# A change to a kernel

A Trainium2 kernel in Tile. Each change is traced through the code before it is run; then its result is given, and at the end why.

## The inputs

From the reference program:

~~~python
D_MODEL = 1024
BATCH = 1
SEQ = 512
DEPTH = 1
D_RNN = D_MODEL
RNN_BLOCKS = 8
RNN_BLOCK_W = D_RNN // RNN_BLOCKS
CONV_RNN = 4
RG_LRU_C = 8.0
DIFF_HEADS = 4
DIFF_HEAD_DIM = 64
DIFF_QK = DIFF_HEADS * 2 * DIFF_HEAD_DIM
DIFF_WIDTH = DIFF_HEADS * 2 * DIFF_HEAD_DIM
FOX_HEADS = 8
FOX_HEAD_DIM = 64
FOX_WIDTH = FOX_HEADS * FOX_HEAD_DIM
N_BUCKETS = 32
MAX_EXACT = N_BUCKETS // 2
MAX_DISTANCE = 128
Q_BLOCK = 128
D_FF = ((8 * D_MODEL // 3 + 127) // 128) * 128
CONV_FFN = 3
N_BRANCH = 3
EPS = 1e-6
IN_WIDTHS = (D_RNN, D_RNN, DIFF_QK, DIFF_QK, DIFF_WIDTH, FOX_WIDTH, FOX_WIDTH, FOX_WIDTH, FOX_HEADS, N_BRANCH * D_MODEL)
N_IN = int(sum(IN_WIDTHS))
IN_SPLITS = tuple(int(v) for v in np.cumsum(IN_WIDTHS)[:-1])
kernel_name = "hybrid_rglru_diffattn_fox_gated_trunk"
~~~

The reference program's inputs, by name, type and shape:

~~~text
x: float32 [1, 512, 1024]
norm1_g: float32 [1, 1024]
w_in: float32 [1, 1024, 8200]
rnn_conv_w: float32 [1, 4, 1024]
rnn_conv_b: float32 [1, 1024]
rg_w_r: float32 [1, 8, 128, 128]
rg_b_r: float32 [1, 1024]
rg_w_i: float32 [1, 8, 128, 128]
rg_b_i: float32 [1, 1024]
rg_a: float32 [1, 1024]
diff_lq1: float32 [1, 64]
diff_lk1: float32 [1, 64]
diff_lq2: float32 [1, 64]
diff_lk2: float32 [1, 64]
diff_subln_g: float32 [1, 128]
rel_bias: float32 [32, 4]
fox_b_f: float32 [1, 8]
gate_b: float32 [1, 3, 1024]
w_br_rnn: float32 [1, 1024, 1024]
w_br_diff: float32 [1, 512, 1024]
w_br_fox: float32 [1, 512, 1024]
w_out: float32 [1, 1024, 1024]
norm2_g: float32 [1, 1024]
ffn_up: float32 [1, 1024, 5632]
ffn_conv_w: float32 [1, 3, 5632]
ffn_conv_b: float32 [1, 5632]
ffn_down: float32 [1, 2816, 1024]
final_g: float32 [1024]
~~~

## The kernel

This version passes the check below. Parts that the changes do not touch are left out, as marked.

~~~python
from contextlib import ExitStack
import numpy as np
import concourse.bass as bass
import concourse.tile as tile
from concourse import bacc, mybir
from concourse.bass_utils import run_bass_kernel_spmd
from concourse.masks import make_identity
F32 = mybir.dt.float32
F32R = mybir.dt.float32r
AF = mybir.ActivationFunctionType
ALU = mybir.AluOpType
ADD, SUB, MUL, MAX = ALU.add, ALU.subtract, ALU.mult, ALU.max
S = 512
D = 1024
KD = D // 128
NT = S // 128
DFF = 2816
# ... lines 18 to 23 stand in the diff
COLS = [("g1", 8), ("cw", 32), ("cb", 8), ("br", 8), ("bi", 8), ("ra", 8), ("gb", 24),
        ("g2", 8), ("fw", 132), ("fb", 44), ("sg", 1)]
COFF = {}
_o = 0
for _n, _w in COLS:
    COFF[_n] = _o
    _o += _w
NCOL = _o
ROFF = {"fbf": 0, "lam": 8}
NROW = 264
T_XR, T_GR, T_DQ, T_DK, T_FQ, T_FK, T_GT = 0, 8, 16, 20, 24, 28, 32
def build(ctx, tc, A, out):
# ... lines 36 to 49 stand in the diff
        return psa.tile([128, 512], F32, name=name, tag="at")
    def small(shape, name):
        return sm.tile(shape, F32, name=name, tag=name)
    def mm(ps, a, b, start, stop):
        PE.matmul(ps, a, b, start=start, stop=stop)
    def mm3(ps, pairs):
        n = len(pairs) * 3
        j = 0
        for (ah, al, bh, bl) in pairs:
            for (a, b) in ((al, bh), (ah, bl), (ah, bh)):
                mm(ps, a, b, j == 0, j == n - 1)
                j += 1
    def load_w(ap, n):
        raw = wpool.tile([128, 1056], F32, name="wr", tag="wr")
        hi = wpool.tile([128, 1056], F32R, name="wh", tag="wh", bufs=2)
        lo = wpool.tile([128, 1056], F32R, name="wl", tag="wl", bufs=2)
        nc.sync.dma_start(raw[:, :n], ap)
# ... lines 67 to 90 stand in the diff
        V.tensor_scalar(den, y, 2.0, None, op0=ADD)
        V.reciprocal(den, den)
        z = small(shape, name + "z")
        V.tensor_mul(z, y, den)
        z2 = small(shape, name + "q")
        V.tensor_mul(z2, z, z)
        p = small(shape, name + "p")
        V.tensor_scalar(p, z2, 2.0 / 15, 2.0 / 13, op0=MUL, op1=ADD)
        for c in (11, 9, 7, 5, 3, 1):
            V.tensor_mul(p, p, z2)
            V.tensor_scalar(p, p, 2.0 / c, None, op0=ADD)
        V.tensor_mul(dst, p, z)
    cols = const.tile([128, NCOL], F32, name="cols")
    SC.dma_start(cols, A["cols"])
    rows = const.tile([128, NROW], F32, name="rows")
    def col(n, j, w=1):
        return cols[:, COFF[n] + j:COFF[n] + j + w]
    xraw = [pg("xraw") for _ in range(KD)]
    for k in range(KD):
        nc.sync.dma_start(xraw[k], A["xT"][:, k, :])
    xh, xl = [], []
    for k in range(KD):
        h = pg("xh", F32R)
        l = pg("xl", F32R)
        SC.activation(h, xraw[k], AF.Copy, scale=col("g1", k))
        V.scalar_tensor_tensor(l, xraw[k], col("g1", k), h, op0=MUL, op1=SUB)
        xh.append(h)
        xl.append(l)
    ss1 = const.tile([128, 2, NT], F32, name="ss1")
    for t in range(NT):
        for hf in range(2):
            xt = pg("xt")
            SC.dma_start(xt, A["x"][128 * t:128 * (t + 1), 512 * hf:512 * (hf + 1)])
            SC.activation(xt, xt, AF.Square, accum_out=ss1[:, hf, t:t + 1])
    ssum = small([128, NT], "ssum")
    V.tensor_add(ssum, ss1[:, 0, :], ss1[:, 1, :])
    rs1c = rsqrt_col(ssum, NT, "rs1", 1.0 / D)
    rs1 = const.tile([128, NT], F32, name="rs1")
    V.tensor_copy(rs1, rs1c)
    ident = const.tile([128, 128], F32, name="ident")
    make_identity(nc, ident)
# ... lines 132 to 135 left out
    mask = const.tile([128, 128], F32, name="mask")
    SC.dma_start(mask, A["mask"])
    flip = const.tile([128, 128], F32, name="flip")
    SC.dma_start(flip, A["flip"])
    SC.dma_start(rows, A["rows"].partition_broadcast(128))
# ... lines 141 to 145 left out
    V.tensor_copy(rsx.rearrange("p (t c) -> p t c", t=NT), rs1.unsqueeze(2).broadcast_to([128, NT, 128]))
    rsb = const.tile([128, 512], F32, name="rsb")
    psr = abank("psr")
    for t in range(NT):
        PE.transpose(psr[:, 128 * t:128 * (t + 1)], rsx[:, 128 * t:128 * (t + 1)], ident)
    SC.copy(rsb, psr)
    bps = abank("bps")
    PE.matmul(bps[0:4, :], relb, oh, start=True, stop=True)
# ... lines 154 to 156 left out
    V.memset(bneg, NEG)
    bdr = dram.tile([4, 640], F32, name="bdr")
    SC.dma_start(bdr[:, 0:512], bsb)
    SC.dma_start(bdr[:, 512:640], bneg)
    slabs = []
    dvh = [None] * NT
    dvl = [None] * NT
    fv = [[None, None] for _ in range(NT)]
    flog = const.tile([128, NT, 8], F32, name="flog")
    def vchunk(ap, ntile, kper, n, evac):
        pst = [bank("psv") for _ in range(NT)]
        for w in range(ntile):
            hi, lo = load_w(ap[w], kper * n)
            for kk in range(kper):
                k = w * kper + kk
                wh = hi[:, kk * n:(kk + 1) * n]
                wl = lo[:, kk * n:(kk + 1) * n]
                for t in range(NT):
                    ts_ = slice(128 * t, 128 * (t + 1))
                    for j, (a, b) in enumerate(((xl[k], wh), (xh[k], wl), (xh[k], wh))):
# ... lines 177 to 182 stand in the diff
        SC.activation(h, ps, AF.Copy, scale=rs1[:, t:t + 1])
        V.scalar_tensor_tensor(l, ps, rs1[:, t:t + 1], h, op0=MUL, op1=SUB)
        dvh[t], dvl[t] = h, l
    def ev_fv(g):
        def ev(t, ps):
            p = pg("fv", F32R)
            pv = p.rearrange("p (u x d) -> p u x d", u=2, x=4)
            src = ps[:, 0:256].rearrange("p (u x d) -> p u x d", u=2, x=2)
            for x in range(2):
                h = pv[:, :, 3 * x, :]
                l = pv[:, :, 1 + x, :]
# ... lines 194 to 206 stand in the diff
        hk = pg("hk")
        SC.dma_start(hk, bass.AP(base.tensor, base.offset, [[1, 128], [1, 512]]))
        pb = abank("psj")
        PE.matmul(pb, flip, hk, start=True, stop=True)
        SC.copy(tl, pb)
        slabs.append(tl)
    lamw = rows[:, ROFF["lam"]:ROFF["lam"] + 256].rearrange("p (a b) -> p a b", a=4)
    lamp = pg("lamp")[:, 0:128].rearrange("p (a b) -> p a b", a=2)
    V.tensor_mul(lamp, lamw[:, 0::2, :], lamw[:, 1::2, :])
    lams = small([128, 2], "lams")
    V.tensor_reduce(lams, lamp, axis=mybir.AxisListType.X, op=ADD)
    lame = small([128, 2], "lame")
    SC.activation(lame, lams, AF.Exp)
# ... lines 220 to 246 stand in the diff
    rex = small([128, 8], "rex")
    SC.activation(rex, rab, AF.Exp, scale=-1.0)
    sp = const.tile([128, 8], F32, name="sp")
    log1p_exp_neg(sp, rex, [128, 8], "ra")
    rmx = small([128, 8], "rmx")
    V.tensor_scalar(rmx, ra, -1.0, 0.0, op0=MUL, op1=MAX)
    V.tensor_add(sp, sp, rmx)
    sp4 = const.tile([128, 8], F32, name="sp4")
    nsp4 = const.tile([128, 8], F32, name="nsp4")
    V.tensor_scalar(sp4, sp, 4.0, None, op0=MUL)
    V.tensor_scalar(nsp4, sp, -4.0, None, op0=MUL)
    hb = const.tile([128, 40], F32, name="hb")
    V.tensor_scalar(hb[:, 0:16], cols[:, COFF["br"]:COFF["br"] + 16], 0.5, None, op0=MUL)
    V.tensor_scalar(hb[:, 16:40], col("gb", 0, 24), 0.5, None, op0=MUL)
    sg8 = const.tile([128, 1], F32, name="sg8")
# ... lines 262 to 267 stand in the diff
        mm3(ps, [(hi[:, 128 * k:128 * (k + 1)], lo[:, 128 * k:128 * (k + 1)], xh[k], xl[k]) for k in range(KD)])
        return ps
# ... lines 270 to 299 stand in the diff
        qk[key, "k"] = (kd, kl)
    def scores(key, m, i):
        qs = qk[key, "q"]
        kd, kl = qk[key, "k"]
        n = 128 * (i + 1)
        a = slice(64 * m, 64 * (m + 1))
        ps = abank("pss")
        mm(ps[:, :n], qs[m][a, 128 * i:n], kl[a, :n], True, False)
        mm(ps[:, :n], qs[m][:, 128 * i:n], kd[m][:, :n], False, True)
        return ps
    def transposed(ws, j):
# ... lines 311 to 318 stand in the diff
    def diff_head(h, res):
        ws = []
        for i in range(NT):
            n = 128 * (i + 1)
            p = []
            nm = small([128, 2], "nm")
            mx = small([128, 2], "mx")
# ... lines 326 to 332 stand in the diff
            V.tensor_scalar(nm, mx, -1.0, None, op0=MUL)
            for m in range(2):
                SC.activation(p[m][:, :n], p[m][:, :n], AF.Exp, bias=nm[:, m:m + 1], accum_out=sm_[:, m:m + 1])
            rc = small([128, 2], "rc")
            V.reciprocal(rc, sm_)
            V.tensor_mul(rc[:, 1:2], rc[:, 1:2], nlam)
            V.tensor_scalar(p[0][:, :n], p[0][:, :n], rc[:, 0:1], None, op0=MUL)
# ... lines 340 to 369 stand in the diff
        V.tensor_mul(v, v, y)
# ... lines 371 to 436 stand in the diff
        xs = pg("xs")
        V.tensor_mul(xs, psx, rsb)
        xc = pg("xc")
        SC.activation(xc, xs, AF.Identity, scale=col("cw", 3 * 8 + c), bias=col("cb", c))
        for j in (2, 1, 0):
            s = 3 - j
            V.scalar_tensor_tensor(xc[:, s:], xs[:, :512 - s], col("cw", j * 8 + c), xc[:, s:], op0=MUL, op1=ADD)
        ch = pg("ch", F32R)
        cl = pg("cl", F32R)
        SC.copy(ch, xc)
        G.tensor_sub(cl, xc, ch)
        st[c] = [rh, rl, xc, ch, cl]
    def rnn_g(c):
        psg = proj(T_GR + c, "psg")
        gr = pg("gr")
        V.tensor_mul(gr, psg, rsb)
        q = pg("gq")
        SC.activation(q, gr, AF.Square)
        V.tensor_scalar(q, q, GELU_A, 1.0, op0=MUL, op1=ADD)
        G.tensor_mul(q, q, gr)
        SC.activation(q, q, AF.Tanh, scale=GELU_C)
        V.scalar_tensor_tensor(gr, q, 1.0, gr, op0=ADD, op1=MUL)
        rh, rl, xc, ch, cl = st[c]
        pr = abank("psg1")
        mm3(pr, [(rh[:, 0:128], rl[:, 0:128], ch, cl)])
        pi = abank("psg2")
        mm3(pi, [(rh[:, 128:256], rl[:, 128:256], ch, cl)])
        t = pg("tr")
        SC.activation(t, pr, AF.Tanh, scale=0.5, bias=hb[:, c:c + 1])
        ti = pg("ti")
        SC.activation(ti, pi, AF.Tanh, scale=0.5, bias=hb[:, 8 + c:9 + c])
        a = pg("a")
        SC.activation(a, t, AF.Exp, scale=nsp4[:, c:c + 1], bias=nsp4[:, c:c + 1])
        SC.activation(t, t, AF.Tanh, scale=sp4[:, c:c + 1], bias=sp4[:, c:c + 1])
        a2 = pg("a2")
        SC.activation(a2, a, AF.Square)
        V.scalar_tensor_tensor(a2, a2, 1.0, t, op0=ADD, op1=MUL)
        V.scalar_tensor_tensor(xc, ti, 1.0, xc, op0=ADD, op1=MUL)
        st[c] = (a, a2, xc, gr)
    def rnn_end(cs):
        for c in cs:
            a, a2, xc, gr = st[c]
            SC.activation(a2, a2, AF.Sqrt, scale=0.25)
        for c in cs:
            a, a2, xc, gr = st[c]
            G.tensor_mul(xc, xc, a2)
# ... lines 483 to 493 stand in the diff
    brw = {}
    def gate(b, c):
        ps = proj(T_GT + 8 * b + c, "psgt")
        z = pg("z")
        V.tensor_mul(z, ps, rsb)
        SC.activation(z, z, AF.Tanh, scale=0.5, bias=hb[:, 16 + 8 * b + c:17 + 8 * b + c])
        gz[b, c] = z
    def prod(b, c):
        if b == 0:
            bh, bl = load_w(A["br_r"][c], 1024)
            ys, n = yr, 8
        else:
            bh, bl = load_w(A["br_d" if b == 1 else "br_f"][c], 512)
            ys, n = (yd, 4) if b == 1 else (yf, 4)
        ps = bank("psbr")
        mm3(ps, [(bh[:, 128 * k:128 * (k + 1)], bl[:, 128 * k:128 * (k + 1)], ys[k][0], ys[k][1])
                 for k in range(n)])
        z = gz[b, c]
        V.scalar_tensor_tensor(z, z, 1.0, ps, op0=ADD, op1=MUL)
        if macc[c] is None:
            macc[c] = z
# ... lines 515 to 520 stand in the diff
        l = pg("ml", F32R)
# ... lines 522 to 574 stand in the diff
    for k in range(KD):
        raw = wpool.tile([128, 1056], F32, name="wr", tag="wr")
# ... lines 577 to 584 stand in the diff
        wo.append(hl)
    x1 = []
    h2h = [pg("h2h", F32R) for _ in range(KD)]
    h2l = [pg("h2l", F32R) for _ in range(KD)]
    for t in range(NT):
        ts_ = slice(128 * t, 128 * (t + 1))
        ss = small([128, 2], "ss2")
        xs = []
        for hf in range(2):
            ps = bank("pswo")
            mm3(ps, [(ms[k][0][:, ts_], ms[k][1][:, ts_], wo[k][hf][0], wo[k][hf][1]) for k in range(KD)])
            x1t = pg("x1")
            nc.sync.dma_start(x1t, A["x"][ts_, 512 * hf:512 * (hf + 1)])
            V.tensor_add(x1t, ps, x1t)
            xs.append(x1t)
            sqj = pg("sqj")
            SC.activation(sqj, x1t, AF.Square, accum_out=ss[:, hf:hf + 1])
        x1.append(xs)
        s1 = small([128, 1], "ss2s")
        V.tensor_add(s1, ss[:, 0:1], ss[:, 1:2])
        rs2 = rsqrt_col(s1, 1, "rs2", 1.0 / D)
        for hf in range(2):
            hx = pg("hx")
            V.tensor_scalar(hx, xs[hf], rs2, None, op0=MUL)
            pt = abank("psh")
            for kk in range(4):
                PE.transpose(pt[:, 128 * kk:128 * (kk + 1)], hx[:, 128 * kk:128 * (kk + 1)], ident)
            for kk in range(4):
                k = 4 * hf + kk
                src = pt[:, 128 * kk:128 * (kk + 1)]
                SC.activation(h2h[k][:, ts_], src, AF.Copy, scale=col("g2", k))
                V.scalar_tensor_tensor(h2l[k][:, ts_], src, col("g2", k), h2h[k][:, ts_], op0=MUL, op1=SUB)
# ... lines 617 to 620 left out
    def up(idx, name, w, b):
        hi, lo = load_w(A["up_t"][idx], 1024)
        ps = bank(name)
        mm3(ps, [(hi[:, 128 * k:128 * (k + 1)], lo[:, 128 * k:128 * (k + 1)], h2h[k], h2l[k]) for k in range(KD)])
        u = pg("u" + name)
        SC.activation(u, ps, AF.Identity, scale=w[2], bias=b)
        for j in (1, 0):
            s = 2 - j
            V.scalar_tensor_tensor(u[:, s:], ps[:, :512 - s], w[j], u[:, s:], op0=MUL, op1=ADD)
        return u
    acts = []
    for c in range(NF):
        ug = up(c, "psug", [col("fw", 44 * j + c) for j in range(3)], col("fb", c))
        uv = up(NF + c, "psuv", [fwh[:, 22 * j + c:22 * j + c + 1] for j in range(3)], fwh[:, 66 + c:67 + c])
        q = pg("gq")
        SC.activation(q, ug, AF.Square)
        V.tensor_scalar(q, q, GELU_A, 1.0, op0=MUL, op1=ADD)
        V.tensor_mul(q, q, ug)
# ... lines 639 to 645 stand in the diff
    for hf in range(2):
        pst = [bank("psd") for _ in range(NT)]
        wd = []
        for p in range(NP):
            wd.append(None)
        held = []
        def dmm(t, k, hi, lo):
            kk = k % 2
            ts_ = slice(128 * t, 128 * (t + 1))
            wh = hi[:, 512 * kk:512 * (kk + 1)]
            wl = lo[:, 512 * kk:512 * (kk + 1)]
            ah, al = acts[k]
            for j, (a, b) in enumerate(((al, wh), (ah, wl), (ah, wh))):
                mm(pst[t], a[:, ts_], b, k == 0 and j == 0, k == NF - 1 and j == 2)
        for p in range(NP):
            hi, lo = load_w(A["dn_t"][hf, p], 1024)
            if p < NP - NLAST:
                for kk in range(2):
                    for t in range(NT):
                        dmm(t, 2 * p + kk, hi, lo)
            else:
                held.append((p, hi, lo))
        for t in range(NT):
            for p, hi, lo in held:
                for kk in range(2):
                    dmm(t, 2 * p + kk, hi, lo)
# ... lines 672 to 674 left out
            SC.activation(sqj, xx, AF.Square, accum_out=ss3[:, t, hf:hf + 1])
    fgp = []
    for hf in range(2):
        fg = pg("fg")
        nc.sync.dma_start(fg, A["final_g"][512 * hf:512 * (hf + 1)].partition_broadcast(128))
        fgp.append(fg)
    for t in range(NT):
        s1 = small([128, 1], "ss3s")
# ... lines 683 to 687 left out
def _bucket():
    n = np.arange(512)
    nf = np.maximum(n, 1).astype(np.float32)
    large = 16 + (np.log(nf / np.float32(16)) / np.float32(np.log(8.0)) * np.float32(16)).astype(np.int32)
    return np.where(n < 16, n, np.minimum(large, 31))
def _tiles(w, kper=8, n=128):
    k, m = w.shape
    a = w.reshape(k // (128 * kper), kper, 128, m // n, n)
    return np.ascontiguousarray(a.transpose(0, 3, 2, 1, 4)).reshape(-1, 128, kper * n)
def layout(i):
    f = {k: np.asarray(v) for k, v in i.items()}
    x = f["x"][0]
    w = f["w_in"][0]
    o = np.cumsum([0, 1024, 1024, 512, 512, 512, 512, 512, 512, 8, 3072])
    part = [w[:, o[j]:o[j + 1]] for j in range(10)]
    cat = np.concatenate
    A = {}
    A["x"] = np.ascontiguousarray(x)
# ... lines 706 to 713 stand in the diff
    A["w_out"] = np.ascontiguousarray(f["w_out"][0])
    A["up_t"] = _tiles(f["ffn_up"][0])
    d = f["ffn_down"][0].reshape(NF // 2, 2, 128, 2, 512).transpose(3, 0, 2, 1, 4)
    A["dn_t"] = np.ascontiguousarray(d).reshape(2, NF // 2, 128, 1024)
    A["rg_t"] = np.ascontiguousarray(cat([f["rg_w_r"][0], f["rg_w_i"][0]], axis=2))
    def c(v):
        return v.reshape(-1, 128).T
    A["cols"] = np.ascontiguousarray(cat([
        c(f["norm1_g"][0]), c(f["rnn_conv_w"][0]), c(f["rnn_conv_b"][0]), c(f["rg_b_r"][0]), c(f["rg_b_i"][0]),
        c(f["rg_a"][0]), c(f["gate_b"][0]), c(f["norm2_g"][0]), c(f["ffn_conv_w"][0]), c(f["ffn_conv_b"][0]),
        c(f["diff_subln_g"][0])], axis=1))
    A["final_g"] = np.ascontiguousarray(f["final_g"])
    A["rows"] = cat([f["fox_b_f"][0], f["diff_lq1"][0], f["diff_lk1"][0], f["diff_lq2"][0],
                     f["diff_lk2"][0]])
    A["rel_bias"] = np.ascontiguousarray(f["rel_bias"])
    A["onehot"] = (np.arange(32)[:, None] == _bucket()[::-1][None, :]).astype(np.float32)
    p = np.arange(128)
    A["mask"] = np.where(p[None, :] <= p[:, None], 0.0, NEG).astype(np.float32)
    A["flip"] = (p[None, :] == 127 - p[:, None]).astype(np.float32)
    return A
def kernel(**inputs):
    arrays = layout(inputs)
    nc = bacc.Bacc("TRN2", target_bir_lowering=False, num_devices=1)
    aps = {n: nc.dram_tensor(n + "_in", a.shape, mybir.dt.from_np(a.dtype), kind="ExternalInput").ap()
           for n, a in arrays.items()}
    out = nc.dram_tensor("y_out", (S, D), F32, kind="ExternalOutput").ap()
    with tile.TileContext(nc) as tc, ExitStack() as ctx:
        build(ctx, tc, aps, out)
    r = run_bass_kernel_spmd(nc, [{n + "_in": a for n, a in arrays.items()}], core_ids=[0])
    return r.results[0]["y_out"].reshape(1, S, D)
~~~

## The check

Each version is built for the chip and then run in the instruction-level simulator with its race detector on. The run must end, and the outputs must be finite and agree with the reference within bounds. A version can fail by a data race, a semaphore race, a deadlock, NaN or inf, wrong values, a read of memory that it has not written, or a refusal by the build. The simulator fills memory that was never written with NaN and refuses most reads of bytes that still belong to an earlier tile. Tile gives a tile its slot at its first write; tiles of one tag take their slots in the order in which the code first writes them, while other ready work may be reordered; a deadlock over slots is found when the kernel is built.

## Change 1, to the kernel above

~~~diff
--- before.py
+++ after.py
@@ -18,6 +18,8 @@
 NF = DFF // 128
 EPS = 1e-6
 NEG = -1.0e30
+NPG = 60
+NAT = 21
 LAM_INIT = 0.2
 GELU_C = 0.7978845608028654
 GELU_A = 0.044715
@@ -36,14 +38,18 @@
     nc = tc.nc
     PE, V, SC, G = nc.tensor, nc.vector, nc.scalar, nc.gpsimd
     const = ctx.enter_context(tc.tile_pool(name="const", bufs=1))
-    page = ctx.enter_context(tc.tile_pool(name="page", bufs=80))
+    page = ctx.enter_context(tc.tile_pool(name="page", bufs=NPG))
     wpool = ctx.enter_context(tc.tile_pool(name="wpool", bufs=3))
     sm = ctx.enter_context(tc.tile_pool(name="sm", bufs=4))
     psm = ctx.enter_context(tc.tile_pool(name="psm", bufs=4, space=bass.MemoryType.PSUM))
     psa = ctx.enter_context(tc.tile_pool(name="psa", bufs=4, space=bass.MemoryType.PSUM))
+    att_ctx = ExitStack()
+    apool = [att_ctx.enter_context(tc.tile_pool(name="apool", bufs=NAT))]
     dram = ctx.enter_context(tc.tile_pool(name="dram", bufs=1, space=bass.MemoryType.DRAM))
     def pg(name, dt=F32):
         return page.tile([128, 512], dt, name=name, tag="pg")
+    def ag(name, dt=F32):
+        return apool[0].tile([128, 512], dt, name=name, tag="at")
     def bank(name):
         return psm.tile([128, 512], F32, name=name, tag="mm")
     def abank(name):
@@ -67,24 +73,29 @@
         SC.copy(hi[:, :n], raw[:, :n])
         V.tensor_sub(lo[:, :n], raw[:, :n], hi[:, :n])
         return hi, lo
-    def split(src, name):
-        h = pg(name + "h", F32R)
-        l = pg(name + "l", F32R)
+    def split(src, name, al=None):
+        al = al or pg
+        h = al(name + "h", F32R)
+        l = al(name + "l", F32R)
         SC.copy(h, src)
         V.tensor_sub(l, src, h)
         return h, l
+    I32 = mybir.dt.int32
     def rsqrt_col(ss, n, out_name, scale):
         v = small([128, n], out_name + "v")
         V.tensor_scalar(v, ss, scale, EPS, op0=MUL, op1=ADD)
-        s = small([128, n], out_name + "s")
-        SC.activation(s, v, AF.Sqrt)
         y = small([128, n], out_name + "y")
-        V.reciprocal(y, s)
         t = small([128, n], out_name + "t")
-        V.tensor_mul(t, v, y)
-        V.tensor_mul(t, t, y)
-        V.tensor_scalar(t, t, -0.5, 1.5, op0=MUL, op1=ADD)
-        V.tensor_mul(y, y, t)
+        V.tensor_scalar(t.bitcast(I32), v.bitcast(I32), 1, None, op0=ALU.logical_shift_right)
+        V.tensor_scalar(y.bitcast(I32), t.bitcast(I32), -1, 0x5F3759DF, op0=MUL, op1=ADD)
+        for _ in range(3):
+            if n == 1:
+                V.scalar_tensor_tensor(t, y, v, y, op0=MUL, op1=MUL)
+            else:
+                V.tensor_mul(t, y, y)
+                V.tensor_mul(t, t, v)
+            V.tensor_scalar(t, t, -0.5, 1.5, op0=MUL, op1=ADD)
+            V.tensor_mul(y, y, t)
         return y
     def log1p_exp_neg(dst, y, shape, name):
         den = small(shape, name + "d")
@@ -177,6 +188,19 @@
                         mm(pst[t][:, :n], a[:, ts_], b, k == 0 and j == 0, k == KD - 1 and j == 2)
         for t in range(NT):
             evac(t, pst[t])
+    def vchunk_t(ap, kper, n, evac):
+        w = [load_w(ap[0], kper * n), load_w(ap[1], kper * n)]
+        for t in range(NT):
+            ts_ = slice(128 * t, 128 * (t + 1))
+            ps = bank("psv")
+            for k in range(KD):
+                hi, lo = w[k // kper]
+                kk = k % kper
+                wh = hi[:, kk * n:(kk + 1) * n]
+                wl = lo[:, kk * n:(kk + 1) * n]
+                for j, (a, b) in enumerate(((xl[k], wh), (xh[k], wl), (xh[k], wh))):
+                    mm(ps[:, :n], a[:, ts_], b, k == 0 and j == 0, k == KD - 1 and j == 2)
+            evac(t, ps)
     def ev_dv(t, ps):
         h = pg("dvh", F32R)
         l = pg("dvl", F32R)
@@ -194,13 +218,11 @@
                 SC.activation(h, src[:, :, x, :], AF.Copy, scale=rs1[:, t:t + 1])
                 V.scalar_tensor_tensor(l, src[:, :, x, :], rs1[:, t:t + 1], h, op0=MUL, op1=SUB)
             fv[t][g] = p
-            if g == 1:
+            if g == 0:
                 V.scalar_tensor_tensor(flog[:, t, :], ps[:, 256:264], rs1[:, t:t + 1],
                                        rows[:, ROFF["fbf"]:ROFF["fbf"] + 8], op0=MUL, op1=ADD)
         return ev
     vchunk(A["wv_d"], 4, 2, 512, ev_dv)
-    vchunk(A["wv_f1"], 2, 4, 264, ev_fv(1))
-    vchunk(A["wv_f0"], 2, 4, 256, ev_fv(0))
     for h in range(4):
         tl = pg("slab")
         base = bdr[h:h + 1, 0:1]
@@ -220,27 +242,6 @@
     nlam = const.tile([128, 1], F32, name="nlam")
     V.tensor_sub(nlam, lame[:, 1:2], lame[:, 0:1])
     V.tensor_scalar(nlam, nlam, -LAM_INIT, None, op0=ADD)
-    fl = flog.rearrange("p t h -> p (t h)")
-    fab = small([128, 32], "fab")
-    SC.activation(fab, fl, AF.Abs)
-    fex = small([128, 32], "fex")
-    SC.activation(fex, fab, AF.Exp, scale=-1.0)
-    fsp = small([128, 32], "fsp")
-    log1p_exp_neg(fsp, fex, [128, 32], "fl")
-    fmx = small([128, 32], "fmx")
-    V.tensor_scalar(fmx, fl, -1.0, 0.0, op0=MUL, op1=MAX)
-    V.tensor_add(fsp, fsp, fmx)
-    psf = abank("psf")
-    for t in range(NT):
-        PE.transpose(psf[0:8, 128 * t:128 * (t + 1)], fsp[:, 8 * t:8 * (t + 1)], ident)
-    nls = pg("nls")[0:8, :]
-    V.tensor_copy(nls, psf[0:8, :])
-    nck = pg("nck")[0:8, :]
-    one8 = pg("one8")[0:8, :]
-    V.memset(one8, 1.0)
-    V.tensor_tensor_scan(nck, one8, nls, 0.0, op0=MUL, op1=ADD)
-    cdr = dram.tile([8, 512], F32, name="cdr")
-    SC.dma_start(cdr, nck)
     ra = col("ra", 0, 8)
     rab = small([128, 8], "rab")
     SC.activation(rab, ra, AF.Abs)
@@ -262,6 +263,28 @@
     V.tensor_scalar(sg8, col("sg", 0), 1.0 - LAM_INIT, None, op0=MUL)
     epsc = const.tile([128, 1], F32, name="epsc")
     V.memset(epsc, EPS)
+    cdr = dram.tile([8, 512], F32, name="cdr")
+    def fox_prep():
+        fl = flog.rearrange("p t h -> p (t h)")
+        fab = small([128, 32], "fab")
+        SC.activation(fab, fl, AF.Abs)
+        fex = small([128, 32], "fex")
+        SC.activation(fex, fab, AF.Exp, scale=-1.0)
+        fsp = small([128, 32], "fsp")
+        log1p_exp_neg(fsp, fex, [128, 32], "fl")
+        fmx = small([128, 32], "fmx")
+        V.tensor_scalar(fmx, fl, -1.0, 0.0, op0=MUL, op1=MAX)
+        V.tensor_add(fsp, fsp, fmx)
+        psf = abank("psf")
+        for t in range(NT):
+            PE.transpose(psf[0:8, 128 * t:128 * (t + 1)], fsp[:, 8 * t:8 * (t + 1)], ident)
+        nls = pg("nls")[0:8, :]
+        V.tensor_copy(nls, psf[0:8, :])
+        nck = pg("nck")[0:8, :]
+        one8 = pg("one8")[0:8, :]
+        V.memset(one8, 1.0)
+        V.tensor_tensor_scan(nck, one8, nls, 0.0, op0=MUL, op1=ADD)
+        nc.sync.dma_start(cdr, nck)
     def proj(idx, name):
         hi, lo = load_w(A["w_t"][idx], 1024)
         ps = bank(name)
@@ -270,30 +293,30 @@
     qk = {}
     def q_tile(key, tq):
         psq = proj(tq, "psq")
-        qf = pg("qf")
+        qf = ag("qf")
         V.scalar_tensor_tensor(qf, psq, 0.125, rsb, op0=MUL, op1=MUL)
         qs = []
         for m in range(2):
             a = slice(64 * m, 64 * (m + 1))
             b = slice(64 * (1 - m), 64 * (2 - m))
-            q = pg("qs", F32R)
+            q = ag("qs", F32R)
             SC.copy(q[a], qf[a])
             V.tensor_sub(q[b], qf[a], q[a])
             qs.append(q)
         qk[key, "q"] = qs
     def k_tile(key, tk):
         psk = proj(tk, "psk")
-        kf = pg("kf")
+        kf = ag("kf")
         V.tensor_mul(kf, psk, rsb)
         kd = []
         for m in range(2):
             a = slice(64 * m, 64 * (m + 1))
             b = slice(64 * (1 - m), 64 * (2 - m))
-            k = pg("kd", F32R)
+            k = ag("kd", F32R)
             SC.copy(k[a], kf[a])
             SC.copy(k[b], kf[a])
             kd.append(k)
-        kl = pg("kl", F32R)
+        kl = ag("kl", F32R)
         for m in range(2):
             a = slice(64 * m, 64 * (m + 1))
             V.tensor_sub(kl[a], kf[a], kd[m][a])
@@ -311,8 +334,8 @@
         ps = abank("pst")
         for i in range(j, NT):
             PE.transpose(ps[:, 128 * i:128 * (i + 1)], ws[i][:, 128 * j:128 * (j + 1)], ident)
-        h = pg("wth", F32R)
-        l = pg("wtl", F32R)
+        h = ag("wth", F32R)
+        l = ag("wtl", F32R)
         SC.copy(h[:, 128 * j:], ps[:, 128 * j:])
         V.tensor_sub(l[:, 128 * j:], ps[:, 128 * j:], h[:, 128 * j:])
         return h, l
@@ -326,7 +349,7 @@
             sm_ = small([128, 2], "sum")
             for m in range(2):
                 ps = scores(("d", h), m, i)
-                sc = pg("sc")
+                sc = ag("sc")
                 V.tensor_tensor_reduce(sc[:, :n], ps[:, :n], slabs[h][:, 512 - n:], 1.0, NEG, ADD, MAX,
                                        mx[:, m:m + 1])
                 p.append(sc)
@@ -340,30 +363,35 @@
             V.scalar_tensor_tensor(p[0][:, :n], p[1][:, :n], rc[:, 1:2], p[0][:, :n], op0=MUL, op1=ADD)
             ws.append(p[0])
             yield
-        wt = []
-        for j in range(NT):
-            wt.append(transposed(ws, j))
-            yield
+        yield "B"
         po = abank("pso")
         hs = slice(128 * h, 128 * (h + 1))
-        for j in range(NT):
+        def av(j):
             wh, wl = wt[j]
             c = slice(128 * j, 512)
             for x, (a, b) in enumerate(((dvl[j][:, hs], wh), (dvh[j][:, hs], wl), (dvh[j][:, hs], wh))):
                 mm(po[:, c], a, b[:, c], j == 0 and x == 0, j == NT - 1 and x == 2)
-        o = pg("o")
+        wt = []
+        for j in range(NT):
+            wt.append(transposed(ws, j))
+            if j:
+                av(j - 1)
+            if j % 2:
+                yield
+        av(NT - 1)
+        o = pg("yd")
         SC.copy(o, po)
-        sq = pg("sq")
+        sq = ag("sq")
         SC.activation(sq, po, AF.Square)
         yield
-        sh, sl = split(sq, "sq")
+        sh, sl = split(sq, "sq", ag)
         yield
         pn = abank("psn")
         mm(pn, ones_r, sl, True, False)
         mm(pn, ones_r, sh, False, True)
-        v = pg("v")
+        v = ag("v")
         V.tensor_scalar(v, pn, 1.0 / 128, EPS, op0=MUL, op1=ADD)
-        y = pg("y")
+        y = ag("y")
         SC.activation(y, v, AF.Sqrt)
         V.reciprocal(y, y)
         V.tensor_mul(v, v, y)
@@ -371,66 +399,73 @@
         V.tensor_scalar(v, v, -0.5, 1.5, op0=MUL, op1=ADD)
         V.tensor_mul(v, v, y)
         V.scalar_tensor_tensor(o, o, sg8, v, op0=MUL, op1=MUL)
-        res.append(split(o, "yd"))
+        res.append(o)
         yield
-    def fox_pair(u, res):
-        o = pg("o")
-        tmp = pg("otmp")
-        for m in range(2):
-            hd = 2 * u + m
-            ckb = pg("ckb")
-            nc.sync.dma_start(ckb, cdr[hd, :].partition_broadcast(128))
-            ckm = pg("ckm")
-            G.tensor_tensor(ckm.rearrange("p (t c) -> p t c", t=NT), ckb.rearrange("p (t c) -> p t c", t=NT),
-                            mask.unsqueeze(1).broadcast_to([128, NT, 128]), op=ADD)
-            ws = []
-            for i in range(NT):
-                n = 128 * (i + 1)
-                ps = scores(("f", u), m, i)
-                sc = pg("sc")
-                mx = small([128, 2], "mx")
-                nm = small([128, 1], "nm1")
-                dg = slice(128 * i, n)
-                if i:
-                    V.tensor_tensor_reduce(sc[:, :128 * i], ps[:, :128 * i], ckb[:, :128 * i], 1.0, NEG, ADD, MAX,
-                                           mx[:, 0:1])
-                V.tensor_tensor_reduce(sc[:, dg], ps[:, dg], ckm[:, dg], 1.0, mx[:, 0:1] if i else NEG, ADD, MAX,
-                                       mx[:, 1:2])
-                V.tensor_scalar(nm, mx[:, 1:2], -1.0, None, op0=MUL)
-                sm_ = small([128, 1], "sum1")
-                SC.activation(sc[:, :n], sc[:, :n], AF.Exp, bias=nm, accum_out=sm_)
-                rc = small([128, 1], "rc1")
-                V.reciprocal(rc, sm_)
-                V.tensor_scalar(sc[:, :n], sc[:, :n], rc, None, op0=MUL)
-                ws.append(sc)
-                if i % 2:
-                    yield
-            wt = []
-            for j in range(NT):
-                wt.append(transposed(ws, j))
-                if j % 2:
-                    yield
-            po = abank("pso")
-            g, uu = u // 2, u % 2
-            vs = slice(256 * uu + 128 * m, 256 * uu + 128 * (m + 1))
-            for j in range(NT):
-                wh, wl = wt[j]
-                c = slice(128 * j, 512)
-                mm(po[:, c], fv[j][g][:, vs], wl[:, c], j == 0, False)
-                mm(po[:, c], fv[j][g][:, vs], wh[:, c], False, j == NT - 1)
-            a = slice(64 * m, 64 * (m + 1))
-            b = slice(64 * (1 - m), 64 * (2 - m))
-            SC.copy(tmp[a], po[b])
-            V.tensor_add(o[a], po[a], tmp[a])
-        res.append(split(o, "yf"))
+    fo = {}
+    def fox_head(hd, res):
+        u, m = hd // 2, hd % 2
+        ckb = ag("ckb")
+        nc.sync.dma_start(ckb, cdr[hd, :].partition_broadcast(128))
+        ckm = ag("ckm")
+        G.tensor_tensor(ckm.rearrange("p (t c) -> p t c", t=NT), ckb.rearrange("p (t c) -> p t c", t=NT),
+                        mask.unsqueeze(1).broadcast_to([128, NT, 128]), op=ADD)
+        ws = []
+        for i in range(NT):
+            n = 128 * (i + 1)
+            ps = scores(("f", u), m, i)
+            sc = ag("sc")
+            mx = small([128, 2], "mx")
+            nm = small([128, 1], "nm1")
+            dg = slice(128 * i, n)
+            if i:
+                V.tensor_tensor_reduce(sc[:, :128 * i], ps[:, :128 * i], ckb[:, :128 * i], 1.0, NEG, ADD, MAX,
+                                       mx[:, 0:1])
+            V.tensor_tensor_reduce(sc[:, dg], ps[:, dg], ckm[:, dg], 1.0, mx[:, 0:1] if i else NEG, ADD, MAX,
+                                   mx[:, 1:2])
+            V.tensor_scalar(nm, mx[:, 1:2], -1.0, None, op0=MUL)
+            sm_ = small([128, 1], "sum1")
+            SC.activation(sc[:, :n], sc[:, :n], AF.Exp, bias=nm, accum_out=sm_)
+            rc = small([128, 1], "rc1")
+            V.reciprocal(rc, sm_)
+            V.tensor_scalar(sc[:, :n], sc[:, :n], rc, None, op0=MUL)
+            ws.append(sc)
+            if i % 2:
+                yield
+        yield "B"
+        po = abank("pso")
+        g, uu = u // 2, u % 2
+        vs = slice(256 * uu + 128 * m, 256 * uu + 128 * (m + 1))
+        def av(j):
+            wh, wl = wt[j]
+            c = slice(128 * j, 512)
+            mm(po[:, c], fv[j][g][:, vs], wl[:, c], j == 0, False)
+            mm(po[:, c], fv[j][g][:, vs], wh[:, c], False, j == NT - 1)
+        wt = []
+        for j in range(NT):
+            wt.append(transposed(ws, j))
+            if j:
+                av(j - 1)
+            if j % 2:
+                yield
+        av(NT - 1)
+        if m == 0:
+            fo[u] = (pg("yf"), ag("otmp"))
+        o, tmp = fo[u]
+        a = slice(64 * m, 64 * (m + 1))
+        b = slice(64 * (1 - m), 64 * (2 - m))
+        SC.copy(tmp[a], po[b])
+        V.tensor_add(o[a], po[a], tmp[a])
+        if m == 1:
+            res.append(o)
         yield
     yr = [None] * KD
     st = {}
     def rnn_x(c):
         rgw = pg("rgw")[:, 0:256]
         nc.sync.dma_start(rgw, A["rg_t"][c])
-        rh = pg("rgh", F32R)[:, 0:256]
-        rl = pg("rgl", F32R)[:, 0:256]
+        rg = pg("rg", F32R)
+        rh = rg[:, 0:256]
+        rl = rg[:, 256:512]
         SC.copy(rh, rgw)
         G.tensor_sub(rl, rgw, rh)
         psx = proj(T_XR + c, "psx")
@@ -483,11 +518,7 @@
             hh = pg("hh")
             V.tensor_tensor_scan(hh, a, xc, 0.0, op0=MUL, op1=ADD)
             V.scalar_tensor_tensor(gr, gr, 0.5, hh, op0=MUL, op1=MUL)
-            h = pg("yrh", F32R)
-            l = pg("yrl", F32R)
-            SC.copy(h, gr)
-            G.tensor_sub(l, gr, h)
-            yr[c] = (h, l)
+            yr[c] = gr
     yd, yf = [], []
     macc = [None] * KD
     gz = {}
@@ -515,6 +546,13 @@
         else:
             G.tensor_add(z, z, macc[c])
             macc[c] = z
+    def ysplit(ys, name):
+        for j in range(len(ys)):
+            h = pg(name + "h", F32R)
+            l = pg(name + "l", F32R)
+            SC.copy(h, ys[j])
+            G.tensor_sub(l, ys[j], h)
+            ys[j] = (h, l)
     ms = []
     def merge(c):
         h = pg("mh", F32R)
@@ -522,53 +560,80 @@
         SC.activation(h, macc[c], AF.Copy, scale=0.5)
         V.scalar_tensor_tensor(l, macc[c], 0.5, h, op0=MUL, op1=SUB)
         ms.append((h, l))
-    def interleave(gens, items):
+    P, PG, PB = 5.2, 6.5, 2.6
+    def qi(kind, h):
+        tq, tk = (T_DQ, T_DK) if kind == "d" else (T_FQ, T_FK)
+        return [(P, lambda: q_tile((kind, h), tq + h)), (P, lambda: k_tile((kind, h), tk + h))]
+    def ri(c):
+        return [(P, lambda: rnn_x(c)), (PG, lambda: rnn_g(c))]
+    def re(cs):
+        return [(0.1, lambda: rnn_end(cs))]
+    def gi(b, c):
+        return [(P, lambda: gate(b, c))]
+    def pi_(b, c):
+        return [(P if b == 0 else PB, lambda: prod(b, c))]
+    def emit(gens, items):
         items = list(items)
-        stages = []
-        for g, n in gens:
-            stages.append((g, n))
-        total = sum(n for _, n in stages)
-        done, used = 0, 0
-        for g, n in stages:
-            for _ in g:
+        live = []
+        pend = list(gens)
+        nst = sum(n for _, n in pend)
+        total = sum(w for w, _ in items)
+        done = used = 0.0
+        live = [g for g, _ in pend]
+        while live:
+            for g in list(live):
+                try:
+                    r = next(g)
+                except StopIteration:
+                    live.remove(g)
+                    continue
+                if r == "B":
+                    live.remove(g)
+                    tails.append(g)
+                    continue
                 done += 1
-                want = min(len(items), (len(items) * done + total - 1) // total)
-                while used < want:
-                    items[used]()
-                    used += 1
-        while used < len(items):
-            items[used]()
-            used += 1
-    def qi(h, tq, key):
-        return [lambda: q_tile((key, h), T_DQ + h if key == "d" else T_FQ + h),
-                lambda: k_tile((key, h), T_DK + h if key == "d" else T_FK + h)]
-    def ri(c):
-        return [lambda: rnn_x(c), lambda: rnn_g(c)]
-    def re(cs):
-        return [lambda: rnn_end(cs)]
-    def gi(b, c):
-        return [lambda: gate(b, c)]
-    def pi_(b, c):
-        return [lambda: prod(b, c)]
-    ND, NX = 11, 9
-    for f in qi(0, 0, "d") + ri(0):
+                while items and used < total * done / nst:
+                    w, f = items.pop(0)
+                    f()
+                    used += w
+        for w, f in items:
+            f()
+    tails = []
+    def unit(gens, items):
+        t = [(g, 6) for g in tails]
+        tails.clear()
+        emit(t + [(g, 4) for g in gens], items)
+    for w, f in qi("d", 0) + ri(0):
         f()
-    plan = [
-        (("d", 0), qi(1, 0, "d") + ri(1) + re((0, 1)) + ri(2)),
-        (("d", 1), qi(2, 0, "d") + ri(3) + re((2, 3)) + ri(4)),
-        (("d", 2), qi(3, 0, "d") + ri(5) + re((4, 5)) + ri(6)),
-        (("d", 3), qi(0, 0, "f") + ri(7) + re((6, 7)) + gi(1, 0) + gi(1, 1) + gi(1, 2)),
-        (("f", 0), qi(1, 0, "f") + pi_(1, 0) + pi_(1, 1) + pi_(1, 2) + [f for c in range(3, 8) for f in gi(1, c) + pi_(1, c)]),
-        (("f", 1), qi(2, 0, "f") + [f for c in range(0, 4) for f in gi(0, c) + pi_(0, c)]),
-        (("f", 2), qi(3, 0, "f") + [f for c in range(4, 8) for f in gi(0, c) + pi_(0, c)]),
-        (("f", 3), [f for c in range(0, 8) for f in gi(2, c)]),
-    ]
-    for (kind, u), items in plan:
-        if kind == "d":
-            interleave([(diff_head(u, yd), ND)], items)
-        else:
-            interleave([(fox_pair(u, yf), NX)], items)
+    g1 = [f for c in range(8) for f in gi(1, c)]
+    p1 = [f for c in range(8) for f in pi_(1, c)]
+    vf = [(10, lambda: vchunk_t(A["wv_f0"], 4, 264, ev_fv(0))), (1, fox_prep),
+          (10, lambda: vchunk_t(A["wv_f1"], 4, 256, ev_fv(1)))]
+    DH, F = diff_head, fox_head
+    sd = [(0.1, lambda: ysplit(yd, "yd"))]
+    sr = [(0.1, lambda: ysplit(yr, "yr"))]
+    p0 = [f for c in range(8) for f in gi(0, c) + pi_(0, c)]
+    unit([DH(0, yd)], qi("d", 1) + ri(1) + re((0, 1)) + ri(2))
+    unit([DH(1, yd)], qi("d", 2) + ri(3) + re((2, 3)) + g1[:2])
+    unit([DH(2, yd)], qi("d", 3) + ri(4) + g1[2:4])
+    unit([DH(3, yd)], qi("f", 0) + vf + g1[4:])
+    unit([F(0, yf)], qi("f", 1)[:1] + ri(5) + re((4, 5)))
+    unit([F(1, yf)], qi("f", 1)[1:] + sd + p1)
+    unit([F(2, yf)], qi("f", 2)[:1] + ri(6))
+    unit([F(3, yf)], qi("f", 2)[1:] + ri(7) + re((6, 7)))
+    unit([F(4, yf)], qi("f", 3)[:1] + sr + p0[:4])
+    unit([F(5, yf)], qi("f", 3)[1:] + p0[4:8])
+    unit([F(6, yf)], p0[8:11])
+    unit([F(7, yf)], p0[11:14])
+    unit([], p0[14:])
+    ysplit(yf, "yf")
+    att_ctx.close()
+    apool[0] = ctx.enter_context(tc.tile_pool(name="fpool", bufs=NAT))
+    for w, f in gi(2, 0) + gi(2, 1):
+        f()
     for c in range(KD):
+        if c + 2 < KD:
+            gate(2, c + 2)
         prod(2, c)
         merge(c)
     wo = []
@@ -577,8 +642,9 @@
         nc.sync.dma_start(raw[:, :1024], A["w_out"][128 * k:128 * (k + 1), :])
         hl = []
         for hf in range(2):
-            h = pg("woh", F32R)
-            l = pg("wol", F32R)
+            al = ag if k < 5 else pg
+            h = al("woh", F32R)
+            l = al("wol", F32R)
             SC.copy(h, raw[:, 512 * hf:512 * (hf + 1)])
             V.tensor_sub(l, raw[:, 512 * hf:512 * (hf + 1)], h)
             hl.append((h, l))
@@ -639,7 +705,7 @@
         SC.activation(q, q, AF.Tanh, scale=GELU_C)
         V.scalar_tensor_tensor(ug, q, 1.0, ug, op0=ADD, op1=MUL)
         V.tensor_mul(ug, ug, uv)
-        acts.append(split(ug, "act"))
+        acts.append(split(ug, "act", ag if c < 10 else None))
     ss3 = const.tile([128, NT, 2], F32, name="ss3")
     NP = NF // 2
     NLAST = 3
@@ -706,8 +772,8 @@
     A["xT"] = np.ascontiguousarray(x.T.reshape(8, 128, 512).transpose(1, 0, 2))
     A["w_t"] = _tiles(cat([part[0], part[1], part[2], part[3], part[5], part[6], part[9]], axis=1))
     A["wv_d"] = _tiles(part[4], 2, 512)
-    A["wv_f0"] = _tiles(part[7][:, :256], 4, 256)
-    A["wv_f1"] = _tiles(cat([part[7][:, 256:], part[8]], axis=1), 4, 264)
+    A["wv_f0"] = _tiles(cat([part[7][:, :256], part[8]], axis=1), 4, 264)
+    A["wv_f1"] = _tiles(part[7][:, 256:], 4, 256)
     A["br_r"] = _tiles(f["w_br_rnn"][0])
     A["br_d"] = _tiles(f["w_br_diff"][0], 4)
     A["br_f"] = _tiles(f["w_br_fox"][0], 4)
~~~

### Trace

1. The diff in its order.
- `NPG = 60`, `NAT = 21`: tag `pg` shrinks from 80 slots; new SBUF pool `apool`, tag `at`, 21 slots; `ag` draws from it.
- `split` takes an allocator.
- `rsqrt_col`: Sqrt and reciprocal replaced by an int32 seed and three Newton rounds; tag `...s` goes.
- New `vchunk_t`, one `psm` bank at a time; `flog` now comes from group 0, and the two fox `vchunk` calls go.
- The fox decay block becomes `fox_prep`; its store moves to `nc.sync`.
- q/k, score and transposed tiles move to `ag`.
- `diff_head` yields `"B"` before its tail and interleaves `av`; `fox_pair` becomes `fox_head` with `fo`.
- `rnn_x` packs `rh`, `rl` in one page; the yr/yd/yf splits move to `ysplit`.
- New scheduler `emit`/`unit` with `tails`; `apool` closed and `fpool` opened; `woh/wol` k<5 and acts c<10 go to `ag`.
- `layout`: the 8 fox gate columns move from `wv_f1` to `wv_f0`.

2. Space. Big tiles were 80 × 2048 = 163840 B and become 81 × 2048 = 165888 B. The three removed `...s` tags had 4 slots padded to 32 B, about 384 B, so growth is about 1.6 KiB. `wpool` is 7 × 4224 = 29568 B, `sm` about 7.8 KB, printed constants about 7 KB: about 210.5 KB against 212992 B (208 KiB, the Trainium skill's usable figure). Whether `oh`, `rsx` and `bsb` are constants or pages stands in left-out lines, so the total cannot be formed. No printed line overflows it.

3. `rsqrt_col`. Is the seed sound in fp32 arithmetic? `logical_shift_right` by 1 runs alone, with no arithmetic op beside it; the skill's VectorE page on scalar operands says logical shifts are exact on raw bits. `-1 * t + 0x5F3759DF` then runs in fp32, exact only below 2^24. Operands lie near 2^29 to 2^30.6, so rounding costs at most about 64 units in the bit pattern, a relative 1e-5 in the seed, far below the seed's own 3.4%. The result is positive and below 2^31. Newton takes 3.4% to 0.18% to 5e-6 to the fp32 floor. With n = 1, `scalar_tensor_tensor(t, y, v, y)` is (y·v)·y with `v` a [128,1] scalar; with n = 4 it is y·y·v. `t` and `y` are written through the bitcast before being read as F32. One doubt remains: the immediate 1 must reach the shift as integer 1. The builder's encoding is not printed; with an int32 operand and a Python int nothing shows otherwise.

4. `vchunk_t` and layout. `_tiles(…, 4, 264)` on 1024×264 gives 2 tiles of 128×1056, matching `ap[0]`, `ap[1]` and the 1056-wide buffers. Two `load_w` results live together meet `bufs=2` exactly. `ps[:, 256:264]` is written by the n = 264 matmuls of g = 0. In `vf`, `ev_fv(0)` fills `flog` for t = 0..3 before `fox_prep` reads it, and `cdr` is stored before F(0) in the next unit reads it.

5. Do 60 pages suffice, program order being one valid schedule? Before unit 1: `xh/xl` 16, dv 8, slabs 4, st[0] 4 = 32. Unit 2's peak is about 38. Unit 4: 16 + dv 8 + yr 4 + st[4] 4 + gates 8 + fv 8 + yd 3 = 51, plus a slab and three transients at most, about 55. Unit 5: at `rnn_x(5)` only dv[3] is left (2): 45 + 6 = 51. Unit 6 after `ysplit(yd)`: 16 + 6 + 8 + 8 + 8 + 1 = 47. Unit 9: yr split 16, `xh/xl` 16, macc 8, fv 8, yf 2 or 3, z and a transient: about 53. The merge loop is near 40. In the w_out stage: ms 16 + wo 12 + h2 16 + x1 8 + hx/sqj 2 = 54. FFN: x1 8 + h2 16 + acts 24 + 3 = 51. All are below 60.

6. Do 21 `at` slots suffice? Unit 2: ws 4 + d1 keys 5 = 9; after the tail's first step 9; q adds 2 lasting, DH1's first step 1, k 3, giving 15; the tail's next transpose reaches 16 or 17. Unit 6 is the heaviest: ws 4 + f0 keys 5 + qs 2 = 11; after the tail's first step 11; k makes 14, `ckb`/`ckm` 16, two `sc` 18; `transposed(2)` releases `ws[2]` by its PE reads before writing h, l: 19, or 20 counted pessimistically. Then `av(1)` drops two. Later fox units repeat this with one `otmp`, which starts after the 19 has passed. For `fpool`: 5 × 4 = 20 weights, then 20 act tiles. All fit.

7. PSUM. Could `po`, open across yields, starve `psa`? Its first write is in `av(0)`, after `transposed(1)`. With `pr` and `pi` of `rnn_g`, 3 of 4 banks are live; only one tail exists per unit. The group's `start` falls on the first matmul, over columns 0:512 of its own bank, so no other group's `first_mm` clears it, by the PSUM page of the Trainium skill. Later j cover only columns already written.

8. Order of items against readers. d1 keys come in unit 1, DH(1) in unit 2. f1 q in unit 5, k in unit 6, F(2) in unit 7; f3 q in unit 9, k in unit 10, F(6) in unit 11. `sd` runs in unit 6; DH3's tail ran out in unit 5, so `yd` has 4 entries. `sr` runs in unit 9, after `re((6, 7))` in unit 8. p0 slices 4, 4, 3, 3, 2 make 16, each gate before its prod. `ysplit` mutates the list in place, so `prod` sees tuples. F(7)'s tail runs in `unit([], …)` before `ysplit(yf)`.

9. `fo`: F(2u)'s tail writes rows 0:64 of `o`, F(2u+1)'s rows 64:128; `res.append(o)` comes only at m = 1, so no half-written page is split. `rg` is 512 wide, halves 0:256 and 256:512, both written before the matmuls. GpSimd's new work in `ysplit` touches SBUF only.

10. `att_ctx.close()` then `fpool`: does a fresh pool reuse bytes with reads outstanding? `apool` is the last SBUF pool opened (`dram` is another space), so it closes on top. The old tiles' accesses are traced, and Tile orders a slot's new first write behind the releases. `apool[0]` is rebound before any later `ag` call.

11. `NLAST = 3` held weights against `bufs=2`: unchanged; matmuls of p = 8 for every t are ready without p = 10, so they can be issued first and release a slot.

12. Weighing: no fault followed. The riskiest new access is the 20th `at` tile in unit 6, closed by `NAT = 21`; next are the integer immediate of the shift and the left-out constants in the space total. The forecast is a pass.

Verdict before the run: it passes the check (chance of passing: 80 in 100).

### Result

The version passed the check.

## Why change 1 passed

A near version deadlocked:

~~~text
DeadlockException: Deadlock detected!
Tile rgl_2380 (needed by I-2382, InstTensorTensor from kernel.py::462) is waiting for a slot of tag 'pg' of pool 'page' (bufs=54); all of that tag's slots are held by dvh_337, dvh_341, dvh_345, dvh_349, dvl_338, dvl_342, dvl_346, dvl_350, fv_1803, fv_1834, fv_1865, fv_1896, fv_2096, fv_2126, fv_2156, fv_2186, rgh_2379, rgw_2377, xh_101, xh_105, xh_109, xh_113, xh_117, xh_121, xh_125, xh_97, xl_102, xl_106, xl_110, xl_114, xl_118, xl_122, xl_126, xl_98, ydh_1431, ydh_1936, ydl_1432, ydl_1937, yrh_1296, yrh_1304, yrh_871, yrh_879, yrl_1297, yrl_1305, yrl_872, yrl_880, z_1339, z_1411, z_1585, z_1 [cut]
[cut]
~~~

From that version to this one (the hunks that bear on the fault; 6 others are left out):

~~~diff
--- before.py
+++ after.py
@@ -19,6 +19,6 @@
 EPS = 1e-6
 NEG = -1.0e30
-NPG = 54
-NAT = 26
+NPG = 60
+NAT = 21
 LAM_INIT = 0.2
 GELU_C = 0.7978845608028654
@@ -365,16 +365,20 @@
             yield
         yield "B"
-        wt = []
-        for j in range(NT):
-            wt.append(transposed(ws, j))
-            yield
         po = abank("pso")
         hs = slice(128 * h, 128 * (h + 1))
-        for j in range(NT):
+        def av(j):
             wh, wl = wt[j]
             c = slice(128 * j, 512)
             for x, (a, b) in enumerate(((dvl[j][:, hs], wh), (dvh[j][:, hs], wl), (dvh[j][:, hs], wh))):
                 mm(po[:, c], a, b[:, c], j == 0 and x == 0, j == NT - 1 and x == 2)
-        o = ag("o")
+        wt = []
+        for j in range(NT):
+            wt.append(transposed(ws, j))
+            if j:
+                av(j - 1)
+            if j % 2:
+                yield
+        av(NT - 1)
+        o = pg("yd")
         SC.copy(o, po)
         sq = ag("sq")
@@ -396,5 +400,5 @@
         V.tensor_mul(v, v, y)
         V.scalar_tensor_tensor(o, o, sg8, v, op0=MUL, op1=MUL)
-        res.append(split(o, "yd"))
+        res.append(o)
         yield
     fo = {}
@@ -457,6 +464,7 @@
         rgw = pg("rgw")[:, 0:256]
         nc.sync.dma_start(rgw, A["rg_t"][c])
-        rh = pg("rgh", F32R)[:, 0:256]
-        rl = pg("rgl", F32R)[:, 0:256]
+        rg = pg("rg", F32R)
+        rh = rg[:, 0:256]
+        rl = rg[:, 256:512]
         SC.copy(rh, rgw)
         G.tensor_sub(rl, rgw, rh)
@@ -511,9 +519,5 @@
             V.tensor_tensor_scan(hh, a, xc, 0.0, op0=MUL, op1=ADD)
             V.scalar_tensor_tensor(gr, gr, 0.5, hh, op0=MUL, op1=MUL)
-            h = pg("yrh", F32R)
-            l = pg("yrl", F32R)
-            SC.copy(h, gr)
-            G.tensor_sub(l, gr, h)
-            yr[c] = (h, l)
+            yr[c] = gr
     yd, yf = [], []
     macc = [None] * KD
@@ -543,4 +547,11 @@
             G.tensor_add(z, z, macc[c])
             macc[c] = z
+    def ysplit(ys, name):
+        for j in range(len(ys)):
+            h = pg(name + "h", F32R)
+            l = pg(name + "l", F32R)
+            SC.copy(h, ys[j])
+            G.tensor_sub(l, ys[j], h)
+            ys[j] = (h, l)
     ms = []
     def merge(c):
@@ -597,20 +608,24 @@
     g1 = [f for c in range(8) for f in gi(1, c)]
     p1 = [f for c in range(8) for f in pi_(1, c)]
-    vf = [(10, lambda: vchunk_t(A["wv_f1"], 4, 264, ev_fv(1))), (10, lambda: vchunk_t(A["wv_f0"], 4, 256, ev_fv(0))),
-          (1, fox_prep)]
+    vf = [(10, lambda: vchunk_t(A["wv_f0"], 4, 264, ev_fv(0))), (1, fox_prep),
+          (10, lambda: vchunk_t(A["wv_f1"], 4, 256, ev_fv(1)))]
     DH, F = diff_head, fox_head
+    sd = [(0.1, lambda: ysplit(yd, "yd"))]
+    sr = [(0.1, lambda: ysplit(yr, "yr"))]
+    p0 = [f for c in range(8) for f in gi(0, c) + pi_(0, c)]
     unit([DH(0, yd)], qi("d", 1) + ri(1) + re((0, 1)) + ri(2))
     unit([DH(1, yd)], qi("d", 2) + ri(3) + re((2, 3)) + g1[:2])
-    unit([DH(2, yd)], qi("d", 3) + g1[2:6] + vf[:1])
-    unit([DH(3, yd)], qi("f", 0) + vf[1:] + g1[6:] + ri(4))
-    unit([F(0, yf)], qi("f", 1)[:1] + ri(5))
-    unit([F(1, yf)], qi("f", 1)[1:] + re((4, 5)) + p1[:4])
-    unit([F(2, yf)], qi("f", 2)[:1] + p1[4:] + ri(6)[:1])
-    unit([F(3, yf)], qi("f", 2)[1:] + ri(6)[1:] + ri(7)[:1])
-    unit([F(4, yf)], qi("f", 3)[:1] + ri(7)[1:] + re((6, 7)) + gi(0, 0))
-    unit([F(5, yf)], qi("f", 3)[1:] + [f for c in range(0, 1) for f in pi_(0, c)] + gi(0, 1) + pi_(0, 1))
-    unit([F(6, yf)], [f for c in range(2, 4) for f in gi(0, c) + pi_(0, c)])
-    unit([F(7, yf)], [f for c in range(4, 6) for f in gi(0, c) + pi_(0, c)])
-    unit([], [f for c in range(6, 8) for f in gi(0, c) + pi_(0, c)])
+    unit([DH(2, yd)], qi("d", 3) + ri(4) + g1[2:4])
+    unit([DH(3, yd)], qi("f", 0) + vf + g1[4:])
+    unit([F(0, yf)], qi("f", 1)[:1] + ri(5) + re((4, 5)))
+    unit([F(1, yf)], qi("f", 1)[1:] + sd + p1)
+    unit([F(2, yf)], qi("f", 2)[:1] + ri(6))
+    unit([F(3, yf)], qi("f", 2)[1:] + ri(7) + re((6, 7)))
+    unit([F(4, yf)], qi("f", 3)[:1] + sr + p0[:4])
+    unit([F(5, yf)], qi("f", 3)[1:] + p0[4:8])
+    unit([F(6, yf)], p0[8:11])
+    unit([F(7, yf)], p0[11:14])
+    unit([], p0[14:])
+    ysplit(yf, "yf")
     att_ctx.close()
     apool[0] = ctx.enter_context(tc.tile_pool(name="fpool", bufs=NAT))
~~~

The page pool is where the near version failed: `NPG` falls from 80 to 60 while tiles live across several units. The rule, from the message and the stated Tile behaviour, is that a first write needs a free slot of its tag.

The near version shows the failure. Its printed holders apart from the `z` tiles come to 46: 16 `xh`/`xl`, 8 `dvh`/`dvl`, 8 `fv`, 4 `ydh`/`ydl`, 8 `yrh`/`yrl`, `rgw` and `rgh`. The list is cut among the `z` tiles; the other 8 of its 54 are likely the eight branch-1 gates, emitted by `g1[:2]`, `g1[2:6]` and `g1[6:]`, the last just before `ri(4)`. `rgl` then had no slot, and the holders waited for that blocked subtraction or for later consumers.

This version raises `NPG` from 54 to 60 and removes pages at that spot. `yr[c] = gr` keeps one page per finished channel instead of two, `res.append(o)` one per head, and `rg[:, 256:512]` puts both gate weights in one page. The splits wait for `ysplit`, placed by `sd` and `sr` next to the products. `ri(4)` moves to the unit before `vf`. Unit 4 then holds about 51 lasting pages (16 + 8 + 4 + 4 + 8 + 8 + 3), below `NPG = 60`. Tile built the program without a deadlock.

The trace in hindsight. Step 5 decided it: its unit-4 and unit-5 sums, 51 and 45 + 6 = 51, recount correctly, as do 54 for the output weights and 51 for the FFN. Its "about 38" for unit 2 is low: 33 pages before the unit, one `yd` page and six in `rnn_g(3)` make 40. Unit 9 holds two `yf` pages at most, not three. Both stay below 60.

Step 3: "at most about 64 units" is false. The constant 0x5F3759DF alone rounds by 33, and where the result is above 2^30 the shifted value rounds by up to 16 and the result by up to 64, so up to 113; Newton still absorbs it.

Step 2 rested on left-out lines: its total of "about 210.5 KB" and the third removed `...s` tag. The pass settles that the pools fit, that the shift immediate works in the simulator, and that 21 `at` slots suffice. The seed on a chip is not run.

To carry over. When a pool is shrunk and work is reordered around it, count the tag's lasting tiles at each scheduled item, including results kept as high/low pairs long before their consumer, and add the transients of the next item.
